# A change to a kernel

A Trainium2 kernel in raw Bass. Each change is traced through the code before it is run; then its result is given, and at the end why.

## The inputs

From the reference program:

~~~python
D_MODEL = 1024
BATCH = 1
SEQ = 128
DEPTH = 1
DEC_BATCH = 1
DEC_SEQ = 512
PAST_LEN = 128
GRID_W = 64
SSD_EXPAND = 2
SSD_D_INNER = SSD_EXPAND * D_MODEL
SSD_HEADDIM = 64
SSD_HEADS = SSD_D_INNER // SSD_HEADDIM
SSD_GROUPS = 8
D_STATE = 128
CONV_W = 5
CHUNK = 128
XBC_DIM = SSD_D_INNER + 2 * SSD_GROUPS * D_STATE
N_HEADS = 16
N_KV_HEADS = 4
HEAD_DIM = D_MODEL // N_HEADS
Q_BLOCK = 128
ROPE_THETA = 10000.0
N_KEYS = 128
N_EXPERTS = N_KEYS * N_KEYS
PEER_HEADS = 8
PEER_TOPK = 16
PEER_DQ = 256
TOK_BLOCK = 128
EPS = 1e-6
IN_SIZES = (SSD_D_INNER, XBC_DIM, SSD_HEADS, SSD_HEADS, N_HEADS * HEAD_DIM,
            N_KV_HEADS * HEAD_DIM, N_KV_HEADS * HEAD_DIM, D_MODEL, D_MODEL)
IN_DIM = SSD_D_INNER + XBC_DIM + 2 * SSD_HEADS + N_HEADS * HEAD_DIM + 2 * N_KV_HEADS * HEAD_DIM + 2 * D_MODEL
kernel_name = "hybrid_ssd_gqa_peer_diffusion_step"
~~~

The reference program's inputs, by name, type and shape:

~~~text
x_prompt: float32 [1, 128, 1024]
x_sample: float32 [1, 512, 1024]
cache_k: float32 [1, 1, 128, 4, 64]
cache_v: float32 [1, 1, 128, 4, 64]
state_ssm_fwd: float32 [1, 1, 32, 64, 128]
state_ssm_bwd: float32 [1, 1, 32, 64, 128]
c: float32 [1, 1024]
c_ctx: float32 [1024]
w_ada: float32 [1, 1024, 6144]
b_ada: float32 [1, 6144]
norm1_w: float32 [1, 1024]
norm2_w: float32 [1, 1024]
w_in: float32 [1, 1024, 9792]
conv_w: float32 [1, 5, 4096]
conv_b: float32 [1, 4096]
a_log_f: float32 [1, 32]
a_log_b: float32 [1, 32]
dt_bias_f: float32 [1, 32]
dt_bias_b: float32 [1, 32]
d_skip: float32 [1, 32]
ssd_norm_w: float32 [1, 2048]
w_ssd_out: float32 [1, 2048, 1024]
q_norm_w: float32 [1, 64]
k_norm_w: float32 [1, 64]
w_attn_out: float32 [1, 1024, 1024]
w_o: float32 [1, 1024, 1024]
w_pq: float32 [1, 1024, 2048]
peer_keys: float32 [1, 8, 2, 128, 128]
peer_u: float32 [1, 16384, 1024]
peer_v: float32 [1, 16384, 1024]
final_norm_w: float32 [1024]
~~~

## The kernel

This version passes the check below. Parts that the changes do not touch are left out, as marked.

~~~python
from contextlib import ExitStack
import concourse.bass as bass
from concourse import mybir
F32 = mybir.dt.float32
F32R = mybir.dt.float32r
U32 = mybir.dt.uint32
BF16 = mybir.dt.bfloat16
ALU = mybir.AluOpType
ACT = mybir.ActivationFunctionType
AX = mybir.AxisListType
P = 128
D = 1024
KD = D // P
T = 640
NT = T // P
TH = T // 2
EPS = 1e-6
UC = 256
HEADS, HP, NS, GROUPS = 32, 64, 128, 8
HPG = HEADS // GROUPS
DI = HEADS * HP
NH, NKV, HD = 16, 4, 64
# ... lines 23 to 27 left out
TD = T - TS
# ... lines 29 to 31 left out
PAD = CW // 2
WC = P + PAD + 4 * P
# ... lines 34 to 36 left out
N_ZG = 16
# ... lines 38 to 50 left out
U_ZG = U_AT + N_AT
U_SO = U_ZG + N_ZG
# ... lines 53 to 60 left out
class Stream:
    def __init__(self, nc, K):
        self.nc, self.K = nc, K
    def load(self, sp, n, slot):
        K = self.K
# ... lines 66 to 69 left out
    def hi(self, act, n, slot, tensor_through=True):
        K = self.K
        act.wait_ge(K.w_loaded[slot], (n - slot + 2) * 8)
        if tensor_through:
            act.wait_ge(K.hilo_free, n + 1)
        self.nc.scalar.activation(K.whi[slot][:, :], K.raw[slot][:, :], ACT.Copy).then_inc(K.w_hi_done, 1)
    def lo(self, dve, n, slot):
        K = self.K
        dve.wait_ge(K.w_hi_done, n + 1)
        self.nc.vector.tensor_tensor(K.wlo[slot][:, :], K.raw[slot][:, :], K.whi[slot][:, :].bitcast(F32),
                                     ALU.subtract).then_inc(K.w_lo_done, 1)
    def ready(self, pe, n):
        pe.wait_ge(self.K.w_lo_done, n + 1)
def mm3(nc, out, lhs, rhs, first, last):
    (lh, ll), (rh, rl) = lhs, rhs
    nc.tensor.matmul(out, lh, rh, start=first, stop=False)
    nc.tensor.matmul(out, lh, rl, start=False, stop=False)
    return nc.tensor.matmul(out, ll, rh, start=False, stop=last)
def phase_modulate(nc, K, ctx):
    S = Stream(nc, K)
    sem = K.phase_semaphores(ctx)
    sb = lambda n, s, d=F32: ctx.enter_context(nc.sbuf_tensor(n, s, d))
# ... lines 92 to 98 left out
    ssq = sb("ssq", [P, NT])
# ... lines 100 to 115 left out
    sq_done = sem("m_sq"); ms_done = sem("m_ms"); rt_done = sem("m_rt"); rstd_done = sem("m_rstd")
    xn_done = sem("m_xn"); xT_done = sem("m_xT"); xT_ev = sem("m_xT_ev"); dt_mm = sem("m_dt_mm"); dt_ev = sem("m_dt_ev"); hf_done = sem("m_hf"); hhi_done = sem("m_hhi"); hlo_done = sem("m_hlo")
    dtw_in = sem("m_dtw_in"); dtw_hi = sem("m_dtw_hi"); dtw_lo = sem("m_dtw_lo")
    row_done = sem("m_row_done"); col_done = sem("m_col"); modc_done = sem("m_modc"); scale_done = sem("m_scale")
# ... lines 120 to 223 left out
    K.x_turned, K.ada_taken, K.steps_split, K.steps_moved, K.lows_done = xT_done, ada_used, dtw_lo, dt_ev, hlo_done
    K.steps_mm, K.masks_made = dt_mm, iota_done
    @block.tensor
    def _(pe):
# ... lines 228 to 260 left out
        wh, wl = (x[0][:, :].rearrange("p (k c) -> p k c", k=KD) for x in (K.whi, K.wlo))
# ... lines 262 to 273 left out
def phase_tokens(nc, K, ctx):
    S = Stream(nc, K)
    sem = K.phase_semaphores(ctx)
    sb = lambda n, s, d=F32: ctx.enter_context(nc.sbuf_tensor(n, s, d))
    PAIRS = N_TOK // 2
    QH, KH = 8, NKV
    PARTS = (3, 4, 2, 5)
    ps, ps_row = K.bank[0:NT], K.bank[NT]
# ... lines 282 to 295 left out
    ss = [sb(f"q_ss{i}", [P, QH]) for i in range(2)]
# ... lines 297 to 308 left out
    bc = lambda ap: ap.partition_broadcast(P).rearrange("p o h -> p (o h)")
# ... lines 310 to 454 left out
    def _(dve):
# ... lines 456 to 462 left out
        def normed(i, t):
# ... lines 464 to 496 left out
            for f, (j, op) in enumerate(((0, ALU.subtract), (1, ALU.add))):
                link(nc.vector.tensor_tensor(t1[:, 0:n], a, tab(0, j), ALU.mult))
                link(nc.vector.tensor_tensor(t2[:, 0:n], b, tab(1, 1 - j), ALU.mult))
                last = nc.vector.tensor_tensor(qo[:, :, :, f, :], t1[:, 0:n], t2[:, 0:n], op)
# ... lines 501 to 562 left out
    def _(pe):
        K.enter(pe)
        def rows(b):
            for j in range(4):
                pe.wait_ge(ada_in[j], 16 * (b + 1))
            for kd in range(KD):
                for j in range(4):
                    nc.tensor.matmul(ps_row[32 * j:32 * j + 2, b % 2 * UC:(b % 2 + 1) * UC], K.silu_c[:, kd, :],
                                     ada[j][:, kd * UC:(kd + 1) * UC], start=(kd == 0), stop=(kd == KD - 1))
            pe.drain().then_inc(ada_used, 1)
# ... lines 573 to 589 left out
        def first_piece():
# ... lines 591 to 593 left out
            wh, wl = (x[0][:, :].rearrange("p (k c) -> p k c", k=KD)[:, :, 0:P] for x in (K.whi, K.wlo))
# ... lines 595 to 598 left out
        def unit(u):
            i, s = u // 2, u % 2
            S.ready(pe, u)
            wh, wl = (x[s][:, :].rearrange("p (k c) -> p k c", k=KD) for x in (K.whi, K.wlo))
# ... lines 603 to 646 left out
def phase_attention(nc, K, ctx):
    S = Stream(nc, K)
    sem = K.phase_semaphores(ctx)
    sb = lambda n, s, d=F32: ctx.enter_context(nc.sbuf_tensor(n, s, d))
    SCALE = float(HD) ** -0.5
    STEPS = [(hp, qt) for hp in range(NH // 2) for qt in range(1, NT)]
# ... lines 653 to 702 left out
    def _(pe):
        def qk(j):
# ... lines 705 to 707 left out
            def score(e, at, n, q_tile, key):
                rows = slice(64 * e, 64 * e + 64)
# ... lines 710 to 730 left out
        def pv(i):
            hp, half = PARTS[i]
            kv = slice((hp // 2) * HD, (hp // 2 + 1) * HD)
            rows = [slice(64 * e, 64 * e + 64) for e in range(2)]
# ... lines 735 to 743 left out
        def piece(p):
# ... lines 745 to 750 left out
            wh, wl = (x[u % 2][:, :].rearrange("p (k c) -> p k c", k=KD) for x in (K.whi, K.wlo))
# ... lines 752 to 838 left out
        K.last_output = lambda dve: output(len(PARTS) - 1)
        K.last_convolution = last_convolution
# ... lines 841 to 891 left out
        K.last_silu = lambda act: silu(GROUPS - 1)
        K.leave(act)
    K.last_store, K.xc_out = (lambda sp: store_xc(sp, GROUPS - 1)), xc_out
    K.all_sums, K.outputs_copied = pv_done, oev
def phase_attn_out(nc, K, ctx):
    S = Stream(nc, K)
    sem = K.phase_semaphores(ctx)
    sb = lambda n, s, d=F32: ctx.enter_context(nc.sbuf_tensor(n, s, d))
    oT = [sb(f"g_oT{i}", [P, KD, T], F32R) for i in range(2)]
    yb = [sb(f"g_yb{i}", [P, 4, TH]) for i in range(2)]
    ps = [[ctx.enter_context(nc.psum_tensor(f"g_ps{s}{i}", [P, TH], F32)) for i in range(4)] for s in range(2)]
    oh_done = sem("g_oh"); ol_done = sem("g_ol"); mm_done = sem("g_mm"); ev_done = sem("g_ev")
    out_done = [sem("g_out0"), sem("g_out1")]
# ... lines 905 to 923 left out
    def _(pe):
        K.enter(pe)
        for i in range(N_AT):
# ... lines 927 to 930 left out
            wh, wl = (x[s][:, :].rearrange("p (k c) -> p k c", k=KD) for x in (K.whi, K.wlo))
# ... lines 932 to 976 left out
    K.yb_evicted, K.yb_out = ev_done, out_done
def phase_ssd(nc, K, ctx):
    S = Stream(nc, K)
    sem = K.phase_semaphores(ctx)
    sb = lambda n, s, d=F32: ctx.enter_context(nc.sbuf_tensor(n, s, d))
    pb = lambda n, s: ctx.enter_context(nc.psum_tensor(n, s, F32))
    XW = HPG * HP
    STEPS = GROUPS * NT
# ... lines 985 to 997 stand in the diff
    stl = sb("s_stl", [P, P]); stu = sb("s_stu", [P, P])
    A = sb("s_A", [P, HPG, P]); B = sb("s_B", [P, HPG, P])
# ... lines 1000 to 1008 stand in the diff
    tr_mm, xb_done, xs_done, st_mm, st_done = sem("s_tr"), sem("s_xb_done"), sem("s_xs_done"), sem("s_stmm"), sem("s_st_done")
    pv_in = [sem("s_pv_in0"), sem("s_pv_in1")]
    pv_done, pv_step, s_out = sem("s_pv_done"), sem("s_pv_step"), sem("s_s_out")
    rT_done, T_mm, sc_mm, E_done, ml_done = sem("s_rT_done"), sem("s_T"), sem("s_sc"), sem("s_E_done"), sem("s_ml")
    A_done, B_done, PM, M_done = sem("s_A_done"), sem("s_B_done"), sem("s_PM"), sem("s_M_done")
# ... lines 1014 to 1019 stand in the diff
        return ap.unsqueeze(len(ap.shape)).to_broadcast(list(ap.shape) + [n])
    def decay(row, c, g):
        return K.decay[:, row, 4 * g + c * HEADS:4 * g + c * HEADS + HPG]
# ... lines 1023 to 1028 left out
    def pieces_of(q):
        return PIECES[pieces_by(q - 1):pieces_by(q)]
# ... lines 1031 to 1034 left out
    def ssd_steps(q):
        a = q if q < STEPS else None
        b = q - NT if NT <= q < NT + STEPS else None
        f = q - NT - 1 if NT + 1 <= q < NT + 1 + STEPS else None
        return a, b, f
    block = K.block
# ... lines 1041 to 1046 stand in the diff
                sp.wait_ge(tr_mm, NT * (g - 1))
            sp.dma_start(xx[g % 2][:, :, :].rearrange("p m t -> p (m t)"), K.xc_dram[g, :, 0:2 * WC]).then_inc(xx_in[g % 2], 16)
            if g >= 3:
                sp.wait_ge(y_mm, NT * (g - 2))
            sp.dma_start(bc[g % 3][:, :, :].rearrange("p m t -> p (m t)"), K.xc_dram[g, :, 2 * WC:4 * WC]).then_inc(bc_in[g % 3], 16)
        def load_states(g):
            if g >= 2:
                sp.wait_ge(y_mm, NT * (g - 1))
            sp.dma_start(pv[g % 2][:, 0, 0, :], K.state_f[:, 4 * g:4 * g + HPG, :].rearrange("p h d -> p (h d)")).then_inc(pv_in[g % 2], 16)
            sp.dma_start(pv[g % 2][:, 3, 1, :], K.state_b[:, 4 * g:4 * g + HPG, :].rearrange("p h d -> p (h d)")).then_inc(pv_in[g % 2], 16)
        def store_states(g):
            sp.wait_ge(st_done, NT * g + NT)
            sp.dma_start(K.out_new_sf[:, 4 * g:4 * g + HPG, :], heads(st[:, 0, 0, :])).then_inc(s_out, 16)
            sp.dma_start(K.out_new_sb[:, 4 * g:4 * g + HPG, :], heads(st[:, 0, 1, :])).then_inc(s_out, 16)
        def store_y(f):
            g, c = f // NT, f % NT
            sp.wait_ge(gz_done, f + 1)
            if g:
                sp.wait_ge(y_out[c], 16 * g)
            sp.dma_start(K.y_dram[c * P:(c + 1) * P, g * XW:(g + 1) * XW], zst[g % 2][:, c, :]).then_inc(y_out[c], 16)
        def store_piece(u, i):
            if u % 2 and i % 2:
                m = u // 2 * 2 + i // 2
                sp.wait_ge(g_copied, m + 1)
                sp.dma_start(K.gate_dram[m], gst[m % 2][:, :, :].rearrange("p a t -> p (a t)")).then_inc(g_out[m % 2], 16)
        load_group(0)
        load_states(0)
        load_group(1)
# ... lines 1075 to 1081 stand in the diff
                load_states(q // NT)
            if q % NT == 1 and 1 <= q // NT <= GROUPS:
                store_states(q // NT - 1)
            if q >= 1:
                for u, i in pieces_of(q - 1):
                    store_piece(u, i)
                f = ssd_steps(q - 1)[2]
                if f is not None:
                    store_y(f)
# ... lines 1091 to 1101 stand in the diff
        K.enter(pool)
        pool.wait_ge(par_in, 16)
# ... lines 1104 to 1113 left out
        def carry(g, n):
# ... lines 1115 to 1118 left out
            pool.wait_ge(st_done, NT * g + (ORDER.index(c) + 1))
            if n:
                pool.wait_ge(pv_done, 6 * g + n)
# ... lines 1122 to 1125 left out
            nc.gpsimd.tensor_tensor(v[:, to - 1, d, :], v[:, to - 1, d, :], st[:, c, d, :], ALU.add).then_inc(pv_done, 1)
# ... lines 1127 to 1157 left out
    def _(pe):
# ... lines 1159 to 1194 left out
        def outputs(f):
            g, c = f // NT, f % NT
            if f:
                pe.wait_ge(y_done, f)
            if c:
                if 4 * g + c > 1:
                    pe.wait_ge(t3_done, 4 * g + (c - 1))
                pe.wait_ge(pv_done, 6 * g + (c + 2))
                nc.tensor.matmul(ps_so[:, :, :], bc[g % 3][:, 1, c0(c):c0(c) + P], pv[g % 2][:, c - 1], start=True, stop=True)
            pe.wait_ge(M_done, f + 1)
            for h in range(HPG):
                mm = nc.tensor.matmul(ps_y[:, h * HP:(h + 1) * HP], M[f % 2][:, h, :], xb[g % 2][:, c, h * HP:(h + 1) * HP],
                                      start=True, stop=True)
            mm.then_inc(y_mm, 1)
        def piece(u, i):
# ... lines 1210 to 1212 left out
            wh, wl = (x[s][:, :].rearrange("p (k c) -> p k c", k=KD) for x in (K.whi, K.wlo))
            if s == 0:
                n, tc = u // 2 * NT + i, slice(i * P, (i + 1) * P)
# ... lines 1216 to 1222 stand in the diff
                m, half = i // 2, i % 2
                n = u // 2 * 2 + m
                if half == 0 and n:
                    pe.wait_ge(g_copied, n)
                cols = slice(m * P, (m + 1) * P)
                for k in range(4 * half, 4 * half + 4):
                    for lhs, rhs, first, last in ((wh, K.hT[0], k == 0, False), (wh, K.hT[1], False, False),
                                                  (wl, K.hT[0], False, k == KD - 1)):
                        for h in range(2):
                            mm = nc.tensor.matmul(ps_g[:, h, 0:TH], lhs[:, k, cols], rhs[:, k, h * TH:(h + 1) * TH],
# ... lines 1233 to 1239 stand in the diff
                between(b)
            if q == 0:
                pe.wait_ge(K.yb_evicted, 4 * (N_AT - 1))
            for u, i in todo[:split_point(todo)]:
# ... lines 1244 to 1246 left out
            if 1 <= q <= STEPS:
                states(q - 1)
            if f is not None:
                outputs(f)
            if a is not None:
# ... lines 1252 to 1257 stand in the diff
        K.enter(act)
        nc.scalar.activation(dAh[:, :, :], K.dtA[:, :, :], ACT.Copy).then_inc(dA_hi, 1)
        nc.scalar.activation(gtr[:, :], K.tri_gt[:, :], ACT.Copy).then_inc(masks_r, 1)
        nc.scalar.activation(ltr[:, :], K.tri_lt[:, :], ACT.Copy).then_inc(masks_r, 1)
        act.wait_ge(dA_lo, 1)
        def token_major(a):
            g, c = a // NT, ORDER[a % NT]
            act.wait_ge(tr_mm, a + 1)
            if a % NT == 0 and g >= 2:
                act.wait_ge(y_mm, NT * (g - 1))
                act.wait_ge(xd_done, NT * (g - 1))
            nc.scalar.activation(xb[g % 2][:, c, :], ps_tr, ACT.Copy).then_inc(xb_done, 1)
        def chunk_states(a):
            g, k = a // NT, a % NT
            act.wait_ge(st_mm, a + 1)
            if g and k == 0:
                act.wait_ge(pv_done, 6 * g - 5)
            if g and k == 1:
                act.wait_ge(pv_done, 6 * g)
            if g and k == 4:
                act.wait_ge(s_out, 32 * g)
            nc.scalar.activation(st[:, ORDER[k]], ps_st[:, :, :], ACT.Copy).then_inc(st_done, 1)
# ... lines 1280 to 1286 left out
        def exps(b):
            act.wait_ge(T_mm, b + 1)
            if b >= 2:
                act.wait_ge(y_mm, b - 1)
            nc.scalar.activation(M[b % 2][:, :, :], ps_T[:, :, :], ACT.Exp).then_inc(E_done, 1)
        def evacuate(u, i):
            if u % 2 == 0:
                n = u // 2 * NT + i
                act.wait_ge(z_mm, n + 1)
                z = zst[u // 2 % 2]
                if u >= 4:
# ... lines 1298 to 1304 stand in the diff
                    nc.scalar.activation(z[:, :, :], z[:, :, :], ACT.Silu).then_inc(z_silu, 1)
            elif i % 2:
                n = u // 2 * 2 + i // 2
                act.wait_ge(g_mm, n + 1)
                if n >= 2:
                    act.wait_ge(g_out[n % 2], 16 * (n // 2))
                nc.scalar.activation(gst[n % 2][:, :, :], ps_g[:, :, 0:TH], ACT.Copy).then_inc(g_copied, 1)
                if i == 3:
                    act.sem_inc(K.hilo_free, 1)
        def squares(f):
            g, c = f // NT, f % NT
            act.wait_ge(gz_done, f + 1)
# ... lines 1317 to 1325 stand in the diff
                    backward_rT(b + 1)
            for u, i in todo[:split_point(todo)]:
# ... lines 1328 to 1333 left out
                token_major(a)
            for u, i in todo[split_point(todo):]:
# ... lines 1336 to 1341 stand in the diff
        K.enter(dve)
        dve.wait_ge(dA_hi, 1)
# ... lines 1344 to 1353 left out
        def masks(b):
# ... lines 1355 to 1358 left out
            nc.vector.tensor_tensor(stu[:, :], ps_sc, K.tri_ge[:, :], ALU.mult).then_inc(ml_done, 1)
        def mix(b):
            g, c = b // NT, b % NT
            dve.wait_ge(ml_done, b + 1)
            at = 4 * g + HEADS
            nc.vector.tensor_tensor(B[:, :, :], stu[:, :].unsqueeze(1).to_broadcast([P, HPG, P]),
                                    per_head(K.dt[:, c, at:at + HPG], P), ALU.mult).then_inc(B_done, 1)
# ... lines 1366 to 1371 left out
        def finish(f):
            g, c = f // NT, f % NT
            dve.wait_ge(y_mm, f + 1)
            dve.wait_ge(xd_done, f + 1)
            if f:
                dve.wait_ge(gz_done, f)
            y = xd[f % 2]
            if c:
                at = 4 * g + c * HEADS
                nc.vector.tensor_tensor(t3[:, :, :].rearrange("p a (h d) -> p a h d", h=HPG),
                                        ps_so[:, :, :].rearrange("p a (h d) -> p a h d", h=HPG),
                                        per_head(K.decay[:, 0:4:3, at:at + HPG], HP), ALU.mult).then_inc(t3_done, 1)
                nc.vector.tensor_tensor(y[:, :], ps_y[:, 0:XW], xd[f % 2][:, :], ALU.add).then_inc(y_step, 1)
                dve.wait_ge(t3_done, 4 * g + c)
                dve.wait_ge(y_step, 8 * g + (2 * c - 1))
                nc.vector.tensor_tensor(y[:, :], y[:, :], t3[:, 0, :], ALU.add).then_inc(y_step, 1)
                dve.wait_ge(y_step, 8 * g + 2 * c)
                nc.vector.tensor_tensor(y[:, :], y[:, :], t3[:, 1, :], ALU.add).then_inc(y_done, 1)
            else:
                nc.vector.tensor_tensor(y[:, :], ps_y[:, 0:XW], xd[f % 2][:, :], ALU.add).then_inc(y_done, 1)
# ... lines 1392 to 1398 stand in the diff
            if b is not None:
                masks(b)
            if f is not None:
                finish(f)
            if a is not None:
                weighted(a)
            if b is not None:
# ... lines 1406 to 1412 stand in the diff
    sb = lambda n, s, d=F32: ctx.enter_context(nc.sbuf_tensor(n, s, d))
    GW = HPG * HP
    NK = DI // P
    with ExitStack() as gate_ctx:
        ga0 = gate_ctx.enter_context(nc.sbuf_tensor("o_ga0", [P, 2, T], F32))
    K.merged_hi_last = sb("o_mhl", [P, 2, T], F32R)
# ... lines 1419 to 1433 stand in the diff
    mm_done = sem("o_mm"); sig_done = sem("o_sig"); scaled = sem("o_scaled"); other = sem("o_other"); added = sem("o_added")
    def merged_high_of(c):
        return K.merged_hi[:, 2 * c:2 * c + 2, :] if c < 3 else K.merged_hi_last[:, :, :]
# ... lines 1437 to 1442 left out
    block = K.block
    @block.sync
# ... lines 1445 to 1464 stand in the diff
        for c in range(4):
            if c:
                S.load(sp, U_SO + 2 * c + 3, 1)
            S.load(sp, U_SO + 2 * c + 4, 0)
# ... lines 1469 to 1473 left out
    def _(pe):
        K.enter(pe)
        pe.sem_inc(K.so_free, 8)
        def token_factors():
            pe.wait_ge(diag_done, NT)
            for t in range(NT):
# ... lines 1480 to 1486 stand in the diff
            g = k // 2
# ... lines 1488 to 1495 stand in the diff
                    mm = nc.tensor.transpose(tr_bank(k, b)[:, at:at + P], y[g % 3][:, t, (k % 2) * P:(k % 2 + 1) * P], K.ident[:, :])
                mm.then_inc(tr_done, 1)
        def product(kk, s, m, wh, wl):
            k, cols = kk % KD, slice(m * P, (m + 1) * P)
            for lhs, rhs, f, l in ((wh, K.yT[0], kk == 0, False), (wh, K.yT[1], False, False), (wl, K.yT[0], False, kk == NK - 1)):
                for h in range(2):
                    mm = nc.tensor.matmul(ps[s][2 * m + h][:, 0:TH], lhs[:, k, cols], rhs[:, kk, h * TH:(h + 1) * TH], start=f, stop=l)
            return mm
# ... lines 1504 to 1518 stand in the diff
                pe.drain().then_inc(K.hilo_free, 1)
            if kk + 2 < NK:
# ... lines 1521 to 1526 stand in the diff
                    for k in range(KD):
                        mm = product(half * KD + k, c % 2, m, *weights(half))
# ... lines 1529 to 1533 left out
    def _(pool):
        K.enter(pool)
        pool.wait_ge(row_done, 2)
# ... lines 1537 to 1543 left out
    def _(act):
        K.enter(act)
        def high(k):
            for b in range(2):
                act.wait_ge(tr_done, 2 * k + b + 1)
                nc.scalar.activation(K.yT[0][:, k, columns(b)], tr_bank(k, b)[:, 0:width(b)], ACT.Copy, scale=wc[:, k:k + 1]).then_inc(hi_done, 1)
# ... lines 1550 to 1569 stand in the diff
                S.hi(act, 2 * c + (U_SO + 2), 0)
            act.wait_ge(ld[s], 48 * (c // 2) + 48)
            nc.scalar.activation(gb[s][:, :, :], gb[s][:, :, :], ACT.Sigmoid).then_inc(sig_done, 1)
# ... lines 1573 to 1581 left out
    def _(dve):
        K.enter(dve)
        def low(k):
            for b in range(2):
                dve.wait_ge(hi_done, 2 * k + b + 1)
                nc.vector.scalar_tensor_tensor(K.yT[1][:, k, columns(b)], tr_bank(k, b)[:, 0:width(b)], wc[:, k:k + 1],
                                               K.yT[0][:, k, columns(b)].bitcast(F32), ALU.mult, ALU.subtract).then_inc(lo_done, 1)
        def merged_low(c):
# ... lines 1590 to 1603 stand in the diff
            s = c % 2
            if c:
                S.lo(dve, 2 * c + (U_SO + 2), 0)
# ... lines 1607 to 1613 left out
            for b in range(4):
                v = ga[s][:, b // 2, (b % 2) * TH:(b % 2 + 1) * TH]
                nc.vector.tensor_tensor(v, v, ps[s][b][:, 0:TH], ALU.mult).then_inc(K.so_free, 1)
# ... lines 1617 to 1624 left out
    K.all_products, K.merged_split = mm_done, ml
def phase_mix_out(nc, K, ctx):
    S = Stream(nc, K)
    sem = K.phase_semaphores(ctx)
    sb = lambda n, s, d=F32: ctx.enter_context(nc.sbuf_tensor(n, s, d))
    high = lambda k: K.merged_hi[:, k, :] if k < 6 else K.merged_hi_last[:, k - 6, :]
# ... lines 1631 to 1638 left out
    ss = sb("x_ss", [P, NT])
    ps = [ctx.enter_context(nc.psum_tensor(f"x_ps{t}", [P, 2 * UC], F32)) for t in range(NT)]
# ... lines 1641 to 1643 left out
    r_done = sem("x_r"); xn_done = sem("x_xn"); tr_done = sem("x_tr"); hf_done = sem("x_hf_done"); hh = sem("x_hh"); hl = sem("x_hl")
# ... lines 1645 to 1667 left out
    def _(pe):
# ... lines 1669 to 1678 left out
        for n in range(U_O, U_PQ):
            i, s = (n - U_O) // 2, n % 2
            S.ready(pe, n)
            wh, wl = (w[s][:, :].rearrange("p (k c) -> p k c", k=KD) for w in (K.whi, K.wlo))
# ... lines 1683 to 1706 left out
    def _(act):
        K.enter(act)
        def squares(t):
            act.wait_ge(res, NT + t + 1)
            if t >= 2:
                act.wait_ge(tr_done, 2 * (t - 1))
            nc.scalar.activation(xn[t % 2], x[:, t, :], ACT.Square, accum_out=ss[:, t:t + 1]).then_inc(sq_done, 1)
# ... lines 1714 to 1716 left out
        def modulated(t):
            for h in range(2):
                n = half(t, h)
                act.wait_ge(tr_done, n + 1)
                for k in range(4):
                    kd = 4 * h + k
                    nc.scalar.activation(hf(t)[:, kd, :], ps_x[n % 3][:, k, :], ACT.Identity,
                                         scale=K.mul2[:, kd, group(t):group(t) + 1],
# ... lines 1725 to 1782 left out
def phase_route(nc, K, ctx):
    S = Stream(nc, K)
    sem = K.phase_semaphores(ctx)
    sb = lambda n, s, d=F32: ctx.enter_context(nc.sbuf_tensor(n, s, d))
# ... lines 1787 to 1802 left out
    BLOCKS = [(0, 1, 3, 8), (24, 4, 4, 4), (40, 8, 8, 1), (48, 0, 1, 16)]
    ps_S = ctx.enter_context(nc.psum_tensor("r_psS", [P, 2, TS], F32))
    ps_D = [ctx.enter_context(nc.psum_tensor(f"r_psD{m}", [P, TD], F32)) for m in range(2)]
    ps = [ps_S[:, 0, :], ps_D[0][:, :], ps_S[:, 1, :], ps_D[1][:, :]]
# ... lines 1807 to 1819 left out
    tr_done = sem("r_tr"); ev_done = sem("r_ev")
# ... lines 1821 to 1851 left out
    def _(pe):
        K.enter(pe)
        def queries(h, s):
# ... lines 1855 to 1857 left out
            wh, wl = (w[s][:, :].rearrange("p (k c) -> p k c", k=KD) for w in (K.whi, K.wlo))
# ... lines 1859 to 2041 left out
def phase_gates(nc, K, ctx):
    sem = K.phase_semaphores(ctx)
    sb = lambda n, s, d=F32: ctx.enter_context(nc.sbuf_tensor(n, s, d))
    TB, Q, HOT = 64, 8, 3
    STEPS, BLOCKS = TB // Q, TD // TB
# ... lines 2047 to 2053 left out
    ps = [[ctx.enter_context(nc.psum_tensor(f"e_ps{u}{i}", [P, Q // 2, P], F32)) for i in range(2)] for u in range(2)]
# ... lines 2055 to 2058 left out
    K.ae_in = sem("p_ae_in"); K.ve_in = [sem("p_ve_in0"), sem("p_ve_in1")]
    K.gate_products, K.gates_copied, K.rows_copied, K.last_gates = mm_done, ev_done, row_done, stage[(BLOCKS - 1) % 2]
    block = K.block
    @block.sync
    def _(sp):
# ... lines 2064 to 2070 left out
        for b in range(G_PAIRED):
            sp.wait_ge(ev_done, 2 * STEPS * (b + 1))
            rows = K.g_pairs[:, :, b].rearrange("n j i t -> j n (i t)")
# ... lines 2074 to 2099 left out
    def _(pe):
        K.enter(pe)
        def rows(t):
            if t:
                pe.wait_ge(row_done, 2 * t)
            for k in range(KD):
                o = ps_h[k // 4][:, k % 4, :]
                nc.tensor.matmul(o, K.h2S[0][:, k, t * P:(t + 1) * P], identr[:, :], start=True, stop=False)
                mm = nc.tensor.matmul(o, K.h2S[1][:, k, t * P:(t + 1) * P], identr[:, :], start=False, stop=True)
            mm.then_inc(row_mm, 1)
# ... lines 2110 to 2141 left out
def phase_experts(nc, K, ctx):
    sem = K.phase_semaphores(ctx)
    sb = lambda n, s, d=F32: ctx.enter_context(nc.sbuf_tensor(n, s, d))
    TB = 64
# ... lines 2146 to 2151 left out
    OUTS = [(t, d) for t in range(NTD) for d in range(2)]
# ... lines 2153 to 2162 left out
    ss = sb("p_ss", [P, NT])
# ... lines 2164 to 2169 left out
    ps_y = [ctx.enter_context(nc.psum_tensor(f"p_py{i}", [P, 512], F32)) for i in range(len(OUTS))]
# ... lines 2171 to 2177 left out
    y_mm = sem("p_y_mm")
    dot_done = sem("p_dot"); sg_done = sem("p_sg_done"); sw_done = sem("p_sw_done"); v_done = sem("p_v_done"); zeroed = sem("p_zero")
    scaled = sem("p_scaled"); summed = sem("p_summed"); sq_done = sem("p_sq_done"); ms_done = sem("p_ms"); rt_done = sem("p_rt")
    r_done = sem("p_r"); o_done = sem("p_o"); out = sem("p_out")
# ... lines 2182 to 2272 left out
    def _(pe):
        K.enter(pe)
        def hidden(r):
            slot = slot_of(u_unit(r))
            pe.wait_ge(K.w_lo_done, u_unit(r) + 1)
            wh, wl = (x[slot][:, :].rearrange("p (k c) -> p k c", k=KD) for x in (K.whi, K.wlo))
# ... lines 2279 to 2372 left out
    def _(dve):
# ... lines 2374 to 2382 left out
        def gated(n, a):
            dve.wait_ge(g_in[n % 2], 32 * (n // 2 + 1))
            for c in range(2):
                rows = a[:, c, :].rearrange("p (b t) -> p b t", t=TB)
# ... lines 2387 to 2491 left out
def run_phase(nc, K, phase, begins=True, ends=True):
    if begins:
        K.new_ctx, K.new_sems, K.phases_left = ExitStack(), [], K.phases_run
        K.phases_run += 1
    phases_left, sem_ctx, sems = K.phases_left, K.new_ctx, K.new_sems
    def phase_semaphores(ctx):
        def sem(name):
            sems.append(sem_ctx.enter_context(nc.semaphore(name)))
            return sems[-1]
        return sem
    def clear_previous(pool):
        if begins:
            for s in K.previous_sems:
                pool.sem_clear(s)
    def enter(engine):
        if begins and phases_left:
            engine.wait_ge(K.left, 5 * phases_left)
    def leave(engine):
        if ends:
            engine.drain().then_inc(K.left, 1)
    K.phase_semaphores, K.clear_previous, K.enter, K.leave = phase_semaphores, clear_previous, enter, leave
    with ExitStack() as ctx:
        phase(nc, K, ctx)
    if ends:
        K.previous_ctx.close()
        K.previous_ctx, K.previous_sems = K.new_ctx, K.new_sems
def build(nc, K):
    ctx = ExitStack()
    with ctx:
        sb = lambda n, s, d=F32: ctx.enter_context(nc.sbuf_tensor(n, s, d))
        sem = lambda n: ctx.enter_context(nc.semaphore(n))
        K.raw = [sb(f"w_raw{i}", [P, 8 * UC]) for i in range(2)]
        K.whi = [sb(f"w_hi{i}", [P, 8 * UC], F32R) for i in range(2)]
        K.wlo = [sb(f"w_lo{i}", [P, 8 * UC], F32R) for i in range(2)]
        K.w_loaded = [sem("w_loaded0"), sem("w_loaded1")]
        K.previous_ctx, K.previous_sems = ExitStack(), []
        K.left, K.phases_run = sem("phases_left"), 0
        K.block = ctx.enter_context(nc.Block())
        K.w_hi_done, K.w_lo_done, K.hilo_free = (sem(n) for n in ("w_hi_done", "w_lo_done", "hilo_free"))
        K.ident, K.ones, K.iota = sb("ident", [P, P]), sb("ones", [P, P]), sb("iota", [P, P])
        K.tri_le, K.tri_gt, K.tri_ge, K.tri_lt = (sb(n, [P, P]) for n in ("tri_le", "tri_gt", "tri_ge", "tri_lt"))
# ... lines 2533 to 2538 stand in the diff
            K.hT = [h_ctx.enter_context(nc.sbuf_tensor(f"hT{i}", [P, KD, T], F32R)) for i in range(2)]
            with ExitStack() as o:
                K.QT = o.enter_context(nc.sbuf_tensor("QT", [P, KD, T], F32))
                with ExitStack() as kv:
# ... lines 2543 to 2545 left out
                    with ExitStack() as banks:
                        K.bank = [K.pieces[:, 0, :], K.pieces[:, 1, :]]
                        K.bank += [banks.enter_context(nc.psum_tensor(f"t_bank{i}", [P, 2 * UC], F32)) for i in range(2, 8)]
                        run_phase(nc, K, phase_modulate, ends=False)
# ... lines 2550 to 2569 stand in the diff
            K.h2S = [s.enter_context(nc.sbuf_tensor(f"h2S{i}", [P, KD, TS], F32R)) for i in range(2)]
            K.h32 = s.enter_context(nc.sbuf_tensor("h32", [P, KD, TD], F32))
            run_phase(nc, K, phase_mix_out, begins=False)
            K.slotsT = s.enter_context(nc.sbuf_tensor("slotsT", [P, 3, TD], F32))
# ... lines 2574 to 2577 left out
        run_phase(nc, K, phase_experts, begins=False)
# ... lines 2579 to 2582 left out
def kernel(**inputs):
# ... lines 2584 to 2588 left out
    w_in = a["w_in"][0]
    z, xs, bc, cc, dtw, qkv, ga, gb = np.split(w_in, [2048, 4096, 5120, 6144, 6208, 7744, 8768], axis=1)
# ... lines 2591 to 2629 left out
    K = Shared()
# ... lines 2631 to 2638 left out
        setattr(K, name, nc.dram_tensor(name, shape, F32, kind="Internal").ap())
# ... lines 2640 to 2645 left out
~~~

## The check

Each version is built for the chip and then run in the instruction-level simulator with its race detector on. The run must end, and the outputs must be finite and agree with the reference within bounds. A version can fail by a data race, a semaphore race, a deadlock, NaN or inf, wrong values, a read of memory that it has not written, or a refusal by the build. The simulator fills memory that was never written with NaN and refuses most reads of bytes that still belong to an earlier tile.

## Change 1, to the kernel above

~~~diff
--- before.py
+++ after.py
@@ -985,13 +985,12 @@
     ORDER = [4, 3, 2, 1, 0]
     SLOTQ = STEPS + NT + 1
     c0 = lambda c: 0 if c == 0 else P + PAD + (c - 1) * P
-    xx = [sb(f"s_xx{i}", [P, 2, WC]) for i in range(2)]
-    bc = [sb(f"s_bc{i}", [P, 2, WC]) for i in range(3)]
+    zst = [sb(f"s_zst{i}", [P, NT, UC]) for i in range(2)]
+    xs = [sb(f"s_xs{i}", [P, 2, XW]) for i in range(2)]
+    pv0 = sb("s_pv0", [P, 4, 2, XW])
+    rT = sb("s_rT", [P, 2, 2, HPG, P], F32R)
     xb = [sb(f"s_xb{i}", [P, NT, XW + NS]) for i in range(2)]
-    xs = [sb(f"s_xs{i}", [P, 2, XW]) for i in range(2)]
-    st = sb("s_st", [P, NT, 2, XW])
-    pv = [sb(f"s_pv{i}", [P, 4, 2, XW]) for i in range(2)]
-    rT = sb("s_rT", [P, 2, 2, HPG, P], F32R)
+    pv = [pv0, sb("s_pv1", [P, 4, 2, XW])]
     dAh = sb("s_dAh", [P, NT, 64], F32R)
     gtr, ltr = sb("s_gtr", [P, P], F32R), sb("s_ltr", [P, P], F32R)
     rTb_done = sem("s_rTb_done"); dA_hi, dA_lo, masks_r = sem("s_dA_hi"), sem("s_dA_lo"), sem("s_masks_r")
@@ -1000,9 +999,15 @@
     M = [sb(f"s_M{i}", [P, HPG, P]) for i in range(2)]
     t3 = sb("s_t3", [P, 2, XW]); xd = [sb(f"s_xd{i}", [P, XW]) for i in range(2)]
     dsk = sb("s_dsk", [P, HEADS])
-    zst = [sb(f"s_zst{i}", [P, NT, UC]) for i in range(2)]; gst = [sb(f"s_gst{i}", [P, 2, TH]) for i in range(2)]
-    ps_z = pb("s_pz", [P, UC]); ps_trs = pb("s_ptr", [P, XW + 2 * NS]); ps_T = pb("s_pT", [P, HPG, P]); ps_so = pb("s_pso", [P, 2, XW])
-    ps_st = pb("s_pst", [P, 2, XW]); ps_y = pb("s_py", [P, XW])
+    st = sb("s_st", [P, NT, 2, XW]); gst = [sb(f"s_gst{i}", [P, 2, TH]) for i in range(2)]
+    bc = [sb(f"s_bc{i}", [P, 2, WC]) for i in range(2)]
+    rows_at = (nc.sbuf_base + 31) // 32 * 32
+    xx = [sb(f"s_xx{i}", [P, 2, WC]) for i in range(2)]
+    bc += [sb("s_bc2", [P, 2, WC])]
+    K.y_rows = [nc.alloc_sbuf_tensor_at(f"o_y{i}", [P, NT, XW], F32, offset=rows_at + i * 4 * NT * XW) for i in range(3)]
+    K.merged_hi = nc.alloc_sbuf_tensor_at("o_mh", [P, 6, T], F32R, offset=rows_at)
+    ps_z = pb("s_pz", [P, 512]); ps_T = pb("s_pT", [P, HPG, P]); ps_so = pb("s_pso", [P, 2, XW]); ps_y = pb("s_py", [P, 512])
+    ps_st = pb("s_pst", [P, 2, XW]); ps_trs = pb("s_ptr", [P, XW + 2 * NS])
     ps_g = pb("s_pg", [P, 2, 512])
     ps_tr, ps_sc = ps_trs[:, 0:XW + NS], ps_trs[:, XW + NS:XW + 2 * NS]
     par_in = sem("s_par"); xx_in = [sem("s_xx_in0"), sem("s_xx_in1")]; bc_in = [sem(f"s_bc_in{i}") for i in range(3)]
@@ -1014,6 +1019,7 @@
     y_mm, xd_done, t3_done, y_step, y_done = sem("s_y"), sem("s_xd_done"), sem("s_t3_done"), sem("s_y_step"), sem("s_y_done")
     y_out = [sem(f"s_y_out{c}") for c in range(NT)]
     z_mm, z_copied, z_silu, gz_done, sq_done = sem("s_zmm"), sem("s_zcp"), sem("s_zsilu"), sem("s_gz"), sem("s_sq_done")
+    K.y_in = [sem(f"o_y_in{i}") for i in range(3)]; K.w_in = sem("o_w_in")
     g_mm, g_copied, g_out = sem("s_gmm"), sem("s_gcp"), [sem("s_gout0"), sem("s_gout1")]
     heads = lambda ap: ap.rearrange("p (h d) -> p h d", d=HP)
     def per_head(ap, n):
@@ -1041,6 +1047,7 @@
     @block.sync
     def _(sp):
         K.enter(sp)
+        sp.dma_start(K.norm_cols[:, :], K.ssd_norm_w).then_inc(K.w_in, 16)
         sp.dma_start(dsk[:, :], K.d_skip.partition_broadcast(P).rearrange("p o h -> p (o h)")).then_inc(par_in, 16)
         def load_group(g):
             if g >= 2:
@@ -1075,7 +1082,16 @@
         for s in range(2):
             sp.wait_ge(K.yb_out[s], 16 * N_AT // 2)
         S.load(sp, U_ZG + 3, 1)
-        for q in range(SLOTQ + 1):
+        def load_rows(g):
+            for c in range(NT):
+                sp.wait_ge(y_out[c], 16 * (g + 1))
+            sp.dma_start(K.y_rows[g % 3][:, :, :], K.y_dram[:, g * XW:(g + 1) * XW].rearrange("(t p) c -> p t c", p=P)).then_inc(K.y_in[g % 3], 16)
+        for q in range(SLOTQ):
+            if q == STEPS + 2:
+                sp.wait_ge(tr_mm, STEPS)
+                sp.wait_ge(y_mm, NT * (GROUPS - 2))
+                for g in range(3):
+                    load_rows(g)
             if q % NT == 0 and 1 <= q // NT and q // NT + 1 < GROUPS:
                 load_group(q // NT + 1)
             if q % NT == 0 and 1 <= q // NT < GROUPS:
@@ -1091,11 +1107,7 @@
                 for u in last_pieces(q - 1):
                     if u + 4 <= N_ZG + 2:
                         S.load(sp, U_ZG + u + 4, u % 2)
-        sp.wait_ge(s_out, GROUPS * 32)
-        for c in range(NT):
-            sp.wait_ge(y_out[c], GROUPS * 16)
-        for s in range(2):
-            sp.wait_ge(g_out[s], GROUPS * 16)
+        K.store_last_y, K.load_y_rows = (lambda sp: store_y(STEPS - 1)), load_rows
         K.leave(sp)
     @block.gpsimd
     def _(pool):
@@ -1216,7 +1228,7 @@
                 if n:
                     pe.wait_ge(z_copied, n)
                 for k in range(KD):
-                    mm = mm3(nc, ps_z[:, :], (K.hT[0][:, k, tc], K.hT[1][:, k, tc]), (wh[:, k, :], wl[:, k, :]),
+                    mm = mm3(nc, ps_z[:, 0:UC], (K.hT[0][:, k, tc], K.hT[1][:, k, tc]), (wh[:, k, :], wl[:, k, :]),
                              k == 0, k == KD - 1)
                 mm.then_inc(z_mm, 1)
             else:
@@ -1233,7 +1245,7 @@
                                                   start=first, stop=last)
                 if half:
                     mm.then_inc(g_mm, 1)
-        for q in range(SLOTQ):
+        for q in range(SLOTQ - 1):
             a, b, f = ssd_steps(q)
             todo = pieces_of(q)
             if b is not None:
@@ -1252,6 +1264,7 @@
                 transposes(a)
             for u, i in todo[split_point(todo):]:
                 piece(u, i)
+        K.last_chunk = lambda pe: outputs(STEPS - 1)
         K.leave(pe)
     @block.scalar
     def _(act):
@@ -1298,7 +1311,7 @@
                     f = n - 2 * NT
                     act.wait_ge(sq_done, f + 1)
                     act.wait_ge(y_out[i], 16 * (f // NT + 1))
-                nc.scalar.activation(z[:, i, :], ps_z[:, :], ACT.Copy).then_inc(z_copied, 1)
+                nc.scalar.activation(z[:, i, :], ps_z[:, 0:UC], ACT.Copy).then_inc(z_copied, 1)
                 if i == NT - 1:
                     act.sem_inc(K.hilo_free, 1)
                     act.wait_ge(z_copied, n + 1)
@@ -1317,9 +1330,9 @@
             nc.scalar.activation(xd[f % 2][:, :], zst[g % 2][:, c, :], ACT.Square, accum_out=K.ssq[:, c, g:g + 1]).then_inc(sq_done, 1)
         backward_rT(0)
         S.hi(act, U_ZG + 1, 1)
-        for q in range(SLOTQ + 1):
+        for q in range(SLOTQ):
             a, b, f = ssd_steps(q)
-            todo = pieces_of(q) if q < SLOTQ else []
+            todo = pieces_of(q)
             if b is not None:
                 exps(b)
                 if b + 1 < STEPS:
@@ -1336,6 +1349,7 @@
                 evacuate(u, i)
             for u in last_pieces(q):
                 S.hi(act, U_ZG + u + 2, u % 2)
+        K.last_squares = lambda act: squares(STEPS - 1)
         K.leave(act)
     @block.vector
     def _(dve):
@@ -1392,7 +1406,7 @@
             dve.wait_ge(y_done, f + 1)
             dve.wait_ge(z_silu, g + 1)
             nc.vector.tensor_tensor(zst[g % 2][:, c, :], y[:, :], zst[g % 2][:, c, :], ALU.mult).then_inc(gz_done, 1)
-        for q in range(SLOTQ + 1):
+        for q in range(SLOTQ - 1):
             a, b, f = ssd_steps(q)
             if q == 1:
                 S.lo(dve, U_ZG + 1, 1)
@@ -1406,7 +1420,11 @@
                 mix(b)
             for u in last_pieces(q - 1):
                 S.lo(dve, U_ZG + u + 2, u % 2)
+        K.last_finish = lambda dve: finish(STEPS - 1)
         K.leave(dve)
+    K.states_out, K.states_carried, K.gates_out, K.squares_done = s_out, pv_done, g_out, sq_done
+    K.states_copied, K.scores_masked, K.y_stepped, K.t3_scaled = st_done, ml_done, y_step, t3_done
+    K.gates_copied, K.y_stored = g_copied, y_out
 def phase_ssd_out(nc, K, ctx):
     S = Stream(nc, K)
     sem = K.phase_semaphores(ctx)
@@ -1419,15 +1437,13 @@
     ga = [ga0, sb("o_ga1", [P, 2, T])]
     gb = [sb(f"o_gb{i}", [P, 2, T]) for i in range(2)]
     mb = [sb(f"o_mb{i}", [P, 2, T]) for i in range(2)]
-    wc = sb("o_wc", [P, NK]); ss = sb("o_ss", [P, NT]); rrow = sb("o_rrow", [P, T])
-    with ExitStack() as rows_ctx:
-        y = [rows_ctx.enter_context(nc.sbuf_tensor(f"o_y{i}", [P, NT, GW], F32)) for i in range(3)]
-    K.merged_hi = sb("o_mh", [P, 6, T], F32R)
+    wc, y = K.norm_cols, K.y_rows
+    ss = sb("o_ss", [P, NT]); rrow = sb("o_rrow", [P, T])
     ps = [[ctx.enter_context(nc.psum_tensor(f"o_ps{s}{i}", [P, 512], F32)) for i in range(4)] for s in range(2)]
     diag = mb[1][:, 0, :].rearrange("p (t c) -> p t c", t=NT)
     HALF = (slice(0, 3), slice(3, NT))
     ld = [sem("o_ld0"), sem("o_ld1")]
-    y_in = [sem(f"o_y_in{i}") for i in range(3)]; w_in = sem("o_w_in")
+    y_in, w_in = K.y_in, K.w_in
     ss_done = sem("o_ss_done"); ms_done = sem("o_ms"); rt_done = sem("o_rt"); r_done = sem("o_r"); diag_done = sem("o_diag_done")
     row_mm = sem("o_row_mm"); row_done = sem("o_row"); tr_done = sem("o_tr"); hi_done = sem("o_hi"); lo_done = sem("o_lo")
     mh = sem("o_mh_done"); ml = sem("o_ml_done")
@@ -1445,20 +1461,19 @@
     def _(sp):
         K.enter(sp)
         def rows(g):
-            if g >= 3:
-                sp.wait_ge(tr_done, 4 * (g - 2))
-            sp.dma_start(y[g % 3][:, :, :], K.y_dram[:, g * GW:(g + 1) * GW].rearrange("(t p) c -> p t c", p=P)).then_inc(y_in[g % 3], 16)
+            sp.wait_ge(tr_done, 4 * (g - 2))
+            K.load_y_rows(g)
         def block_dmas(c, s):
             sp.dma_start(ga[s][:, :, :], K.gate_dram[2 * c:2 * c + 2].rearrange("m p t -> p m t")).then_inc(ld[s], 16)
             sp.dma_start(gb[s][:, :, :], K.gate_dram[KD + 2 * c:KD + 2 * c + 2].rearrange("m p t -> p m t")).then_inc(ld[s], 16)
             sp.dma_start(mb[s][:, :, :], K.yb_dram[2 * c:2 * c + 2].rearrange("m p t -> p m t")).then_inc(ld[s], 16)
-        rows(0)
-        sp.dma_start(wc[:, :], K.ssd_norm_w).then_inc(w_in, 16)
-        rows(1)
-        rows(2)
+        K.store_last_y(sp)
         S.load(sp, U_SO + 3, 1)
         for g in range(3, GROUPS):
             rows(g)
+        for s in range(2):
+            sp.wait_ge(K.gates_out[s], GROUPS * 16)
+        sp.wait_ge(K.squares_done, GROUPS * NT)
         block_dmas(0, 0)
         sp.wait_ge(row_mm, 1)
         block_dmas(1, 1)
@@ -1480,7 +1495,7 @@
                 for h in range(2):
                     a, b = max(t * P, h * TH), min((t + 1) * P, (h + 1) * TH)
                     if a < b:
-                        mm = nc.tensor.matmul(ps[1][2 + h][:, a - h * TH:b - h * TH], K.ones[:, :], diag[:, t, a - t * P:b - t * P],
+                        mm = nc.tensor.matmul(ps[1][h][:, a - h * TH:b - h * TH], K.ones[:, :], diag[:, t, a - t * P:b - t * P],
                                               start=True, stop=True)
             mm.then_inc(row_mm, 1)
         def transposes(k):
@@ -1488,8 +1503,10 @@
             pe.wait_ge(y_in[g % 3], 16 * (g // 3 + 1))
             if k >= 2:
                 pe.wait_ge(lo_done, 2 * (k - 1))
-            if k == 1:
-                pe.wait_ge(row_done, 2)
+            if k == 0:
+                pe.wait_ge(K.states_copied, GROUPS * NT)
+                pe.wait_ge(K.scores_masked, GROUPS * NT)
+                pe.wait_ge(K.gates_copied, 2 * GROUPS)
             for b in range(2):
                 for t in range(HALF[b].start, HALF[b].stop):
                     at = (t - HALF[b].start) * P
@@ -1504,15 +1521,20 @@
         def weights(half):
             return [x[half][:, :].rearrange("p (k c) -> p k c", k=KD) for x in (K.whi, K.wlo)]
         transposes(0)
-        token_factors()
         transposes(1)
+        K.last_chunk(pe)
         for kk in range(NK):
             half = kk // KD
             if kk % KD == 0:
                 S.ready(pe, U_SO + half)
             pe.wait_ge(lo_done, 2 * kk + 2)
             for m in range(2):
+                if kk == 0 and m == 1:
+                    pe.wait_ge(K.t3_scaled, GROUPS * (NT - 1))
+                    pe.wait_ge(K.y_stepped, 2 * GROUPS * (NT - 1) - 1)
                 mm = product(kk, 0, m, *weights(half))
+            if kk == NK - 2:
+                token_factors()
             if kk == NK - 1:
                 mm.then_inc(mm_done, 1)
             if kk % KD == KD - 1:
@@ -1521,6 +1543,8 @@
                 transposes(kk + 2)
         for c in range(1, 4):
             pe.wait_ge(K.so_free, 4 * c + 4)
+            if c == 1:
+                pe.wait_ge(row_done, 2)
             for half in range(2):
                 S.ready(pe, 2 * c + (U_SO + half))
                 for m in range(2):
@@ -1550,20 +1574,25 @@
         def merged_high(c):
             act.wait_ge(added, c + 1)
             nc.scalar.activation(merged_high_of(c), K.merged[:, 2 * c:2 * c + 2, :], ACT.Copy).then_inc(mh, 1)
-        act.wait_ge(ms_done, 1)
-        nc.scalar.activation(ss[:, :], ss[:, :], ACT.Sqrt).then_inc(rt_done, 1)
-        act.wait_ge(r_done, 1)
-        for t in range(NT):
-            nc.scalar.activation(diag[:, t, :], K.ident[:, :], ACT.Copy, scale=ss[:, t:t + 1]).then_inc(diag_done, 1)
         act.wait_ge(w_in, 16)
-        high(0)
+        for k in range(NK):
+            if k == 8:
+                act.wait_ge(K.y_stored[NT - 1], 16 * GROUPS)
+            high(k)
+            if k == 1:
+                K.last_squares(act)
+            if k == 3:
+                act.wait_ge(ms_done, 1)
+                nc.scalar.activation(ss[:, :], ss[:, :], ACT.Sqrt).then_inc(rt_done, 1)
+            if k == 4:
+                act.wait_ge(r_done, 1)
+                for t in range(NT):
+                    nc.scalar.activation(diag[:, t, :], K.ident[:, :], ACT.Copy, scale=ss[:, t:t + 1]).then_inc(diag_done, 1)
+            if k == 12:
+                S.hi(act, U_SO + 2, 0)
         act.wait_ge(row_mm, 1)
         for h in range(2):
-            nc.scalar.activation(rrow[:, h * TH:(h + 1) * TH], ps[1][2 + h][:, 0:TH], ACT.Copy).then_inc(row_done, 1)
-        for k in range(1, NK):
-            high(k)
-            if k == 12:
-                S.hi(act, U_SO + 2, 0)
+            nc.scalar.activation(rrow[:, h * TH:(h + 1) * TH], ps[1][h][:, 0:TH], ACT.Copy).then_inc(row_done, 1)
         for c in range(4):
             s = c % 2
             if c:
@@ -1590,14 +1619,22 @@
             dve.wait_ge(mh, c + 1)
             nc.vector.tensor_tensor(K.merged_lo[:, 2 * c:2 * c + 2, :], K.merged[:, 2 * c:2 * c + 2, :],
                                     merged_high_of(c).bitcast(F32), ALU.subtract).then_inc(ml, 1)
-        nc.vector.tensor_reduce(ss[:, :], K.ssq[:, :, :], axis=AX.X, op=ALU.add).then_inc(ss_done, 1)
-        dve.wait_ge(ss_done, 1)
-        nc.vector.tensor_scalar(ss[:, :], ss[:, :], 1.0 / DI, EPS, ALU.mult, ALU.add).then_inc(ms_done, 1)
-        dve.wait_ge(rt_done, 1)
-        nc.vector.reciprocal(ss[:, :], ss[:, :]).then_inc(r_done, 1)
         dve.wait_ge(w_in, 16)
+        dve.wait_ge(K.states_out, GROUPS * 32)
+        dve.wait_ge(K.states_carried, GROUPS * 6)
         for k in range(NK):
             low(k)
+            if k == 1:
+                K.last_finish(dve)
+                S.lo(dve, U_SO + 1, 1)
+            if k == 2:
+                dve.wait_ge(K.squares_done, GROUPS * NT)
+                nc.vector.tensor_reduce(ss[:, :], K.ssq[:, :, :], axis=AX.X, op=ALU.add).then_inc(ss_done, 1)
+                dve.wait_ge(ss_done, 1)
+                nc.vector.tensor_scalar(ss[:, :], ss[:, :], 1.0 / DI, EPS, ALU.mult, ALU.add).then_inc(ms_done, 1)
+            if k == 3:
+                dve.wait_ge(rt_done, 1)
+                nc.vector.reciprocal(ss[:, :], ss[:, :]).then_inc(r_done, 1)
             if k == 14:
                 S.lo(dve, U_SO + 2, 0)
         for c in range(4):
@@ -2533,6 +2570,7 @@
         K.mul1, K.add1, K.mul2, K.add2 = (sb(n, [P, KD, 2]) for n in ("mul1", "add1", "mul2", "add2"))
         K.silu_c = sb("silu_c", [P, KD, 2])
         K.ssq = sb("ssd_ssq", [P, NT, GROUPS])
+        K.norm_cols = sb("ssd_norm_cols", [P, DI // P])
         K.dt, K.dtA = sb("dt", [P, NT, 64]), sb("dtA", [P, NT, 64])
         K.decay = sb("decay", [P, 6, NT * HEADS])
         with ExitStack() as h_ctx:
@@ -2550,20 +2588,20 @@
                         run_phase(nc, K, phase_tokens, begins=False)
                     run_phase(nc, K, phase_attention, ends=False)
                 run_phase(nc, K, phase_attn_out, begins=False)
-            run_phase(nc, K, phase_ssd)
+            run_phase(nc, K, phase_ssd, ends=False)
         K.so_free = sem("so_free")
         with ExitStack() as m:
             K.merged = m.enter_context(nc.sbuf_tensor("merged", [P, KD, T], F32))
         K.merged_lo = sb("merged_lo", [P, KD, T], F32R)
         with ExitStack() as yc:
             K.yT = [yc.enter_context(nc.sbuf_tensor(f"yT{i}", [P, DI // P, T], F32R)) for i in range(2)]
-            run_phase(nc, K, phase_ssd_out, ends=False)
+            run_phase(nc, K, phase_ssd_out, begins=False, ends=False)
         K.h2D = [sb(f"h2D{i}", [P, KD, TD], F32R) for i in range(2)]
         flat = K.merged[:, :, :].rearrange("p k t -> p (k t)")
         K.hrow, K.ysum = (flat[:, i * NTS * D:(i + 1) * NTS * D].rearrange("p (t d) -> p t d", t=NTS) for i in range(2))
         K.sidx, K.sgate = (flat[:, 4 * D + i * NTS * SLOTS:4 * D + (i + 1) * NTS * SLOTS].bitcast(d).rearrange("p (t s) -> p t s", t=NTS)
                            for i, d in enumerate((U32, F32)))
-        K.g_out = [sem("g_out0"), sem("g_out1")]
+        K.g_out = [sem("gate_rows0"), sem("gate_rows1")]
         K.gathered = [sem(f"gathered{b}") for b in range(RING)]
         with ExitStack() as s:
             v_at = nc.sbuf_base
~~~

### Trace

1. Hunks in order.
- Tile order in `phase_ssd`: zst, xs, pv0, rT first; st, gst, two bc, xx and the third bc last. `K.y_rows` (3) and `K.merged_hi` go at `rows_at`, over xx and bc[2].
- PSUM: ps_z and ps_y become 512 wide; bank order z, T, so, y, st, trs, g, g.
- `K.y_in`, `K.w_in` are made earlier; `norm_cols` is loaded at the start of ssd.
- SP: `load_rows(0..2)` at q == 42; last store and end waits removed.
- PE and DVE run 45 trips, ACT and SP 46; the last outputs, finish, squares and store become callables.
- ssd_out: no phase barrier; token_factors move to `ps[1][h]` after kk = 14; sums move into the k loop.
- build: `ends=False`, `begins=False`, `gate_rows` names.

2. Trip counts. STEPS = 40, SLOTQ = 46. f = q - 6, so f = 39 falls at q = 45. PE and DVE now stop at q = 44 (f = 38), and the callables supply f = 39. SP at q = 45 stores f = 38; `store_last_y` supplies 39. DVE formerly made low halves for `last_pieces(44)` at q = 45; u = 15 gives U_ZG+17 = U_SO+1, which is exactly `S.lo(dve, U_SO + 1, 1)` at k == 1. ACT still reaches q = 44 and 45. The PIECES table is left out; the new U_SO+1 call fits pieces ending at q = 44.

3. Do the SBUF layouts agree? Let S be the ssd base, just past hT. Offsets: zst 0–10240, xs –14336, pv0 –22528, rT –30720, xb –46080, pv1 –54272, dAh –55552, masks and stl/stu –57600, A, B –61696, M –65792, t3 –67840, xd –69888, dsk –70016, st –80256, gst –85376, bc[0..1] to about 95648, then rows. merged_lo starts at hT0, so yT0 spans S-20480 to 20480 and yT1 spans 20480 to 61440. ga0/mhl, ga1, gb, mb then end at 92160, ss about 92192, rrow about 94752. That is below `rows_at`. y_rows need 3 × 5120 = 15360 bytes and xx, xx, bc[2] give 3 × 5136 = 15408, so the rows stay on dead tiles. merged_hi is 6 × 640 × 4 = 15360. Space under mix_out's left-out tiles is not printed.

4. Rows loaded over xx and bc[2] at q = 42. xx is read by transposes: `sp.wait_ge(tr_mm, STEPS)`. bc[2] last holds group 5, used by outputs up to f = 29: `y_mm` ≥ 30. The DRAM source is guarded by y_out[c] ≥ 16(g+1) for all c. Reuse at g = 3 waits `tr_done` 4, i.e. k = 0, 1 finished.

5. PSUM at transposes(0). The tr_bank definition is left out; the old `k == 1` wait on the rows in `ps[1][2+h]` points to even k on ps[1][0..1] and odd k on ps[1][2..3]. Those banks held st, trs and g. The waits are st_done 40, ml_done 40 and g_copied 16 (8 odd units × 2). All three final counts match, and token_major precedes the last chunk_states.

6. Products into ps[0]. m = 0 writes old z and T; ACT read both before high(0), and PE waits lo_done 2, which follows hi_done. m = 1 writes old so and y, read by finish(39). t3 totals 8 × 4 = 32, and y_step totals 64 with the 63rd being the ps_y read of chunk 39. `2 * GROUPS * (NT - 1) - 1` = 63 is right.

7. Can the new interleaving deadlock? PE: transposes 0, 1, then outputs(39) needing y_done 39, t3 31, pv_done 48, M 40, all from earlier trips. DVE: low(0), low(1) need high(0), high(1), which need only those transposes; then finish(39) needs y_mm 40. ACT after high(1): squares(39) needs gz_done 40. SP: the last store needs gz_done 40, then the U_SO+3 load needs the raw slot freed by S.lo, then rows(3). PE needs rows(3) only at transposes(6). ACT at k = 3 waits ms_done, produced after low(2); DVE at k = 3 waits rt_done after low(3), which needs high(3), already issued. r_done feeds k = 4. diag is ready before kk = 14. No cycle.

8. token_factors use ps[1][0..1]. At kk = 14 PE has waited lo_done 30, so tile 14 was read by both engines, and tile 16 does not exist. ACT copies rrow after row_mm, and c == 1 waits `row_done` 2 before writing ps[1].

9. Early writes over live ssd tiles. high(0..1) write old hT1, whose last PE readers precede the transposes; matmuls complete in program order, as the Trainium skill's TensorE page says. low(0..1) write pv0's tail and rT: group 6 outputs precede the transposes, `pv_done` ≥ 48 covers Pool on pv0, and Pool's last rT writes are behind the `E_done` 40 that DVE waited for in mix(39). outputs(39) reads pv[1], xb[1], M[1], bc[1]; their places are written only after last_finish. diag covers bc[0] (group 6); ss and rrow cover bc[1] after its use.

10. zst is overwritten by yT0 k = 8..11. zst1 (k = 10, 11) is the source of the stores f = 35..39, yet ACT waits only `K.y_stored[NT - 1]` ≥ 128. Are c = 0..3 closed? Group 6 is: SP waited y_out[c] ≥ 112 before issuing group 7's stores. For group 7, load_rows(7) waits on them but high(10) needs only rows(5). The Trainium skill's DMA page states that in one queue of one engine a later completed descriptor means earlier ones have finished reading, though not writing. All five stores are equal 128-partition DMAs issued from SP, hence the same 16 rings, and here only the read side matters. So the f = 39 completion covers the reads; whether the detector credits this is not printed.

11. DMAs over the rest. block_dmas(0, 0) covers M, st, gst: gates_out 128 each; squares_done 40 follows gz_done 40, which follows DVE's states_out 256 and states_carried 48. gate_dram is therefore stored too. block_dmas(1, 1) waits row_mm, after diag was read.

12. Sums and names. ssq is complete at squares_done 40 before the reduce. norm_cols is loaded before high(0) by w_in 16. With the ssd end gone, attn_out's "g_out0/1" would still be open when K.g_out is made; the new names avoid the clash. Live semaphores look near 130 at most, against the 256 on the core, of which some are reserved, though part is left out.

13. Forecast: every bank, row buffer and moved callable has a closing count, and no cycle appears. The riskiest access is high(10) over zst1, closed by `act.wait_ge(K.y_stored[NT - 1], 16 * GROUPS)` through same-queue read order. A pass is expected; a data race there is the main alternative.

Verdict before the run: it passes the check (chance of passing: 73 in 100).

### Result

The version passed the check.

## Why change 1 passed

A near version failed with a data race:

~~~text
RaceCondition: Single-core race (core 0)
WRITE(s_zst0) without proper synchronization with prior op READ(g_yb1) that updates g_out1 to 32, but this WRITE only waited on g_out1 >= 16. The prior op is SDMA packets on HWDGE queue of SP (qSPDynamicHW) engines 0,1,2,3,4,5,6,7,8,9,10,11,12,13,14,15 (#98 on engine 0).
Prior Instruction I-6080 :  SP DMACopy wait:S[g_ev]>=16 out=[dt.float32@yb_dram_set+491520:[[640, 128], [81920, 2], [1, 640]]] in=[dt.float32@g_yb1_set:[[1280, 128], [640, 2], [1, 640]]] queue=qSPDynamicHW mode=Copy oob_is_err=True cce_op=AluOpType.bypass single_packet=False ant_dge_precooked=True  update:S[g_out1]+=16
[cut]
~~~

From that version to this one:

~~~diff
--- before.py
+++ after.py
@@ -986,9 +986,10 @@
     SLOTQ = STEPS + NT + 1
     c0 = lambda c: 0 if c == 0 else P + PAD + (c - 1) * P
+    zst = [sb(f"s_zst{i}", [P, NT, UC]) for i in range(2)]
+    xs = [sb(f"s_xs{i}", [P, 2, XW]) for i in range(2)]
+    pv0 = sb("s_pv0", [P, 4, 2, XW])
+    rT = sb("s_rT", [P, 2, 2, HPG, P], F32R)
     xb = [sb(f"s_xb{i}", [P, NT, XW + NS]) for i in range(2)]
-    xs = [sb(f"s_xs{i}", [P, 2, XW]) for i in range(2)]
-    st = sb("s_st", [P, NT, 2, XW])
-    pv = [sb(f"s_pv{i}", [P, 4, 2, XW]) for i in range(2)]
-    rT = sb("s_rT", [P, 2, 2, HPG, P], F32R)
+    pv = [pv0, sb("s_pv1", [P, 4, 2, XW])]
     dAh = sb("s_dAh", [P, NT, 64], F32R)
     gtr, ltr = sb("s_gtr", [P, P], F32R), sb("s_ltr", [P, P], F32R)
@@ -999,5 +1000,5 @@
     t3 = sb("s_t3", [P, 2, XW]); xd = [sb(f"s_xd{i}", [P, XW]) for i in range(2)]
     dsk = sb("s_dsk", [P, HEADS])
-    zst = [sb(f"s_zst{i}", [P, NT, UC]) for i in range(2)]; gst = [sb(f"s_gst{i}", [P, 2, TH]) for i in range(2)]
+    st = sb("s_st", [P, NT, 2, XW]); gst = [sb(f"s_gst{i}", [P, 2, TH]) for i in range(2)]
     bc = [sb(f"s_bc{i}", [P, 2, WC]) for i in range(2)]
     rows_at = (nc.sbuf_base + 31) // 32 * 32
@@ -1424,4 +1425,5 @@
     K.states_out, K.states_carried, K.gates_out, K.squares_done = s_out, pv_done, g_out, sq_done
     K.states_copied, K.scores_masked, K.y_stepped, K.t3_scaled = st_done, ml_done, y_step, t3_done
+    K.gates_copied, K.y_stored = g_copied, y_out
 def phase_ssd_out(nc, K, ctx):
     S = Stream(nc, K)
@@ -1505,4 +1507,5 @@
                 pe.wait_ge(K.states_copied, GROUPS * NT)
                 pe.wait_ge(K.scores_masked, GROUPS * NT)
+                pe.wait_ge(K.gates_copied, 2 * GROUPS)
             for b in range(2):
                 for t in range(HALF[b].start, HALF[b].stop):
@@ -1574,4 +1577,6 @@
         act.wait_ge(w_in, 16)
         for k in range(NK):
+            if k == 8:
+                act.wait_ge(K.y_stored[NT - 1], 16 * GROUPS)
             high(k)
             if k == 1:
~~~

The easy break was at the entry of `phase_ssd`, not its tail. SP only later executes `sp.wait_ge(K.yb_out[s], 16 * N_AT // 2)`, so the last `g_yb1` store may still be reading when ACT starts.

The message says so: that read raises `g_out1` to 32, while the `s_zst0` write had waited for 16. This rule, that the engine's overwrite must be ordered behind the full count of that store or of a later DMA on the same rings, comes from the message and the DMA page.

By the printed sizes, counted from the end of hT, `g_yb1` spans about 66560 to 71680. The near version put `zst[0]` at about 70016. Its first copy waits only for `z_mm`, which has no path to that store. The first kernel had 25680 more bytes of xx and bc ahead of it, which put zst beyond `g_yb1`.

Here `zst = [sb(f"s_zst{i}", [P, NT, UC]) for i in range(2)]` stands first, over old QT, whose engine users `K.enter` bars. `st` takes the risky place. Likely it is safe because its write follows the group loads, which SP queues behind the store; the waits linking them are left out.

The move puts zst under yT0 tiles 8 to 11, and `act.wait_ge(K.y_stored[NT - 1], 16 * GROUPS)` covers that.

On a chip. No chip run of this version is shown, and a pass in the simulator leaves that open.

The trace in hindsight. The forecast was right. Step 10 decided the tail: yT0 tile 8 starts where `zst[0]` does, tiles 10 and 11 cover `zst[1]`, and only `y_out[4]` at 128 is awaited. The result settles its doubt: the detector accepted that wait.

The counts 48, 63, 32, 30 and 15360 against 15408 recount.

The trace left out the entry side: no step asked which attn_out store still reads bytes under the moved zst, st or dsk, which is what stopped the near version. That fault is absent here.

Step 2 rested on the unseen PIECES table, step 5 on an inferred `tr_bank`, and step 12 on an estimate of live semaphores; the build settles the last.

To carry over. When a change reorders tiles at the start of a phase, place each moved tile over the previous phase's tiles in bytes, and check that its first write is ordered behind the full count of any DMA still reading there or of a later DMA on the same rings, or is itself such a later DMA, as well as checking the phase's end.
